# A change to a kernel

A Trainium2 kernel in Tile for eight cores. Each change is traced through the code before it is run; then its result is given, and at the end why.

## The inputs

From the reference program:

~~~python
D_MODEL = 2048
BATCH = 1
SEQ = 256
DEPTH = 2
NORM_EPS = 1e-6
MLSTM_HEADS = 8
MLSTM_DQK = D_MODEL // 16
MLSTM_DV = D_MODEL // 8
MLSTM_CHUNK = 64
SSD_D_INNER = D_MODEL
SSD_HEADDIM = 64
SSD_HEADS = SSD_D_INNER // SSD_HEADDIM
SSD_STATE = 128
SSD_GROUPS = 8
SSD_CONV = 4
SSD_CHUNK = 128
ATTN_HEADS = 16
ATTN_HEAD_DIM = D_MODEL // ATTN_HEADS
MOBA_BLOCK = 256
MOBA_TOPK = 3
MOBA_Q_CHUNK = 16
ROPE_THETA = 10000.0
D_FF = (8 * D_MODEL + 3 * 256 - 1) // (3 * 256) * 256
MLSTM_QK_W = MLSTM_HEADS * MLSTM_DQK
MLSTM_V_W = MLSTM_HEADS * MLSTM_DV
SSD_BC_W = SSD_GROUPS * SSD_STATE
SSD_XBC_W = SSD_D_INNER + 2 * SSD_BC_W
IN_SPLITS = (MLSTM_QK_W, MLSTM_QK_W, MLSTM_V_W, MLSTM_V_W, MLSTM_HEADS, MLSTM_HEADS,
             SSD_D_INNER, SSD_XBC_W, SSD_HEADS)
IN_COLS = sum(IN_SPLITS)
MIX_W = MLSTM_V_W + SSD_D_INNER
kernel_name = 'hybrid_mlstm_ssd_moba_block'
~~~

The reference program's inputs, by name, type and shape, before any split over the cores:

~~~text
x: bfloat16 [1, 256, 2048]
l0_norm_mix: bfloat16 [2048]
l0_w_in: bfloat16 [2048, 12336]
l0_mlstm_gate_bias: bfloat16 [16]
l0_mlstm_norm: bfloat16 [2048]
l0_ssd_conv_w: bfloat16 [4, 4096]
l0_ssd_conv_b: bfloat16 [4096]
l0_ssd_dt_bias: bfloat16 [32]
l0_ssd_a_log: bfloat16 [32]
l0_ssd_d: bfloat16 [32]
l0_ssd_norm: bfloat16 [2048]
l0_w_out: bfloat16 [4096, 2048]
l0_norm_ffn: bfloat16 [2048]
l0_ffn_gate: bfloat16 [2048, 5632]
l0_ffn_up: bfloat16 [2048, 5632]
l0_ffn_down: bfloat16 [5632, 2048]
l1_norm_mix: bfloat16 [2048]
l1_w_qkv: bfloat16 [2048, 6144]
l1_w_o: bfloat16 [2048, 2048]
l1_norm_ffn: bfloat16 [2048]
l1_ffn_gate: bfloat16 [2048, 5632]
l1_ffn_up: bfloat16 [2048, 5632]
l1_ffn_down: bfloat16 [5632, 2048]
final_norm: bfloat16 [2048]
~~~

## The kernel

This version passes the check below. Parts that the changes do not touch are left out, as marked.

~~~python
import numpy as np
import concourse.tile as tile
from concourse import mybir, bass
BF = mybir.dt.bfloat16
F32 = mybir.dt.float32
H16 = mybir.dt.float16
ALU = mybir.AluOpType
AF = mybir.ActivationFunctionType
AX = mybir.AxisListType
A8 = ("core_a", "core_b", "hbm")
EPS = 1e-6
HS = 2.0 ** -5
NEG = -1.0e30
GROUPS = [list(range(8))]
# ... lines 15 to 34 left out
def _rope_tables():
    half = 64
# ... lines 37 to 42 left out
def kernel(tc, ins, outs):
    nc = tc.nc
    V, S, P, T, SP = nc.vector, nc.scalar, nc.gpsimd, nc.tensor, nc.sync
    pid = SP.partition_id()
    vpid = V.partition_id()
    rope_dram = nc.inline_tensor(_rope_tables(), name="rope_tab")
    ET = mybir.EngineType
    with (
        tc.manual_schedule(engines={ET.PE, ET.Pool, ET.SP, ET.DVE, ET.Activation}),
        tc.sbuf_pool(name="wts", bufs=1) as wp,
        tc.sbuf_pool(name="cst", bufs=1) as cp,
        tc.sbuf_pool(name="xch", bufs=1) as xp,
        tc.sbuf_pool(name="wk", bufs=1) as wk,
        tc.psum_pool(name="acc", bufs=4) as pacc,
        tc.psum_pool(name="sm", bufs=4) as psm,
    ):
        def acc(shape, dt=F32, name="acc"):
            return pacc.tile(shape, dt, tag="acc", name=name)
        def sm(shape, dt=F32, name="sm"):
            return psm.tile(shape, dt, tag="sm", name=name)
        ident = cp.tile([128, 128], BF, name="ident")
        tri = cp.tile([128, 256], BF, name="tri")
        maskp = cp.tile([128, 2, 128], F32, name="maskp")
        maskb = cp.tile([128, 128], BF, name="maskb")
        ones = cp.tile([128, 128], BF, name="ones")
        onesf = cp.tile([128, 128], F32, name="onesf")
        identf = cp.tile([128, 128], F32, name="identf")
        identh = cp.tile([128, 128], H16, name="identh")
        mhalf = cp.tile([128, 2], F32, name="mhalf")
        P.memset(ident[:], 0.0)
        P.affine_select(out=ident[:], in_=ident[:], compare_op=ALU.not_equal, fill=1.0,
                        base=0, pattern=[[-1, 128]], channel_multiplier=1)
        V.memset(ones[:], 1.0)
        V.memset(onesf[:], 1.0)
        V.memset(mhalf[:], -0.5)
        P.memset(tri[:], 1.0)
        P.affine_select(out=tri[:, 0:128], in_=tri[:, 0:128], compare_op=ALU.is_ge, fill=0.0,
                        base=0, pattern=[[1, 128]], channel_multiplier=-1)
        P.memset(maskp[:], 0.0)
        P.affine_select(out=maskp[:], in_=maskp[:], compare_op=ALU.is_ge, fill=NEG,
                        base=0, pattern=[[0, 2], [1, 128]], channel_multiplier=-1)
# ... lines 84 to 89 stand in the diff
            i = eng.dma_start(out=out, in_=in_)
            if len(paced) >= depth:
                tc.add_manual_dep(i.ins, paced[-depth].ins.name,
                                  mybir.DependencyInfo(mybir.DependencyClass.Sync, mybir.DependencyReason.DATA),
                                  reason="pace")
            paced.append(i)
        def ldk(t, src, step=4, n=16, c=slice(None)):
            for k in range(0, n, step):
                ld(t[:, k:k + step, c], src[:, k:k + step])
        x = ins["x"]
        stg = xp.tile([128, 6, 2048], BF, name="stg", tag="hb")
        xn = [stg[:, 0], stg[:, 1]]
        sqj, sqj2 = stg[:, 2], stg[:, 3]
        xT = stg[:, 4:6].bitcast(H16).rearrange("p a (k t) -> p (a k) t", t=256)
        s0 = xp.tile([128, 8256], BF, name="s0", tag="mx")
        cdg = s0[:, 0:2048].rearrange("p (i f) -> p i f", i=16)
        wg = s0[:, 2048:2816].rearrange("p (k f) -> p k f", k=16)
        gst = wk.tile([48, 128], BF, name="gst")
        win = ins["l0_w_in"].rearrange("(k p) c -> p k c", p=128)
        cw = ins["l0_ssd_conv_w"]
        cb = ins["l0_ssd_conv_b"]
        xcut = (0, 512, 1280, 2048)
        for c0, c1 in zip(xcut, xcut[1:]):
            SP.dma_start(out=xn[0][:, c0:c1], in_=x[0, 0:128, c0:c1])
# ... lines 114 to 119 stand in the diff
        SP.dma_start(out=wg[:, :, 16:48], in_=win[:, :, 12304:12336])
        brow = cp.tile([1, 64], BF, name="brow")
        wv = wp.tile([128, 16, 256], BF, name="wv", tag="wa")
        wB = wp.tile([128, 16, 128], BF, name="wB", tag="d0")
        wC = wp.tile([128, 16, 128], BF, name="wC", tag="d1")
        wxs = wp.tile([128, 16, 256], BF, name="wxs", tag="wb")
        wq = wp.tile([128, 16, 128], BF, name="wq", tag="d2")
        wkk = wp.tile([128, 16, 128], BF, name="wkk", tag="d3")
        wo_ = wp.tile([128, 16, 256], BF, name="wo_", tag="wc")
        wz = wp.tile([128, 16, 256], BF, name="wz", tag="wd")
        def ld_in(w, c0, n, step):
            for k in range(0, 16, step):
                SP.dma_start(out=w[:, k:k + step], in_=win[:, k:k + step, bass.ds(pid * n + c0, n)])
        ld_in(wxs, 8208, 256, 4)
        SP.dma_start(out=brow[:, 0:16], in_=ins["l0_mlstm_gate_bias"][:].unsqueeze(0))
        SP.dma_start(out=brow[:, 16:48], in_=ins["l0_ssd_dt_bias"][:].unsqueeze(0))
# ... lines 136 to 148 stand in the diff
        for i, nm in enumerate(gains):
            SP.dma_start(out=gst[36 + 2 * i:38 + 2 * i, :], in_=ins[nm].rearrange("(i p) -> i p", p=128))
        ld_in(wkk, 1024, 128, 16)
        ld_in(wv, 2048, 256, 8)
        ld_in(wo_, 4096, 256, 8)
# ... lines 154 to 159 stand in the diff
            ld(wout[:, k:k + 4], wov[:, k:k + 4])
        CH = ((0, 256), (256, 512), (512, 704))
# ... lines 162 to 173 stand in the diff
            wdh = wp.tile([128, 4, 256], BF, name="wdh", tag="dh")
            for j in range(5):
                for r in range(0, 8, 4):
                    ld(wdn[j][:, r:r + 4], d[r:r + 4, j * 128:(j + 1) * 128, :].rearrange("r p c -> p r c"))
            for u in range(2):
                ld(wdh[u * 64:(u + 1) * 64, :, :],
                   d.rearrange("(q u) n c -> u n q c", u=2)[u, 640:704, :, :])
            return wdn, wdh
        load_gu(0, 0)
        depth = 2
        load_gu(0, 1)
        load_gu(0, 2)
        def rstd_col(out, ss, mult, eps):
            n = ss.shape[-1]
            V.tensor_scalar(out=out, in0=ss, scalar1=mult, scalar2=eps, op0=ALU.mult, op1=ALU.add)
            P.tensor_tensor(out=out, in0=out, in1=mhalf[:, 0:n], op=ALU.pow)
# ... lines 190 to 193 left out
        def rep_row(out_ps, col):
            T.matmul(out_ps, lhsT=onesf[:], rhs=diag(col)[:], start=True, stop=True)
        def rep2(name, cols):
            ps = sm([128, 256], name=name)
# ... lines 198 to 200 left out
        def run(ops, hook=None, at=0):
            for n, (o, l, r) in enumerate(ops):
                if n == at and hook is not None:
                    hook()
                T.matmul(o, lhsT=l, rhs=r, start=(n == 0), stop=(n == len(ops) - 1), skip_group_check=True)
        ssq = wk.tile([128, 2, 2], F32, name="ssq")
        sc0 = wk.tile([128, 2], F32, name="sc0")
        sc0b = wk.tile([128, 2], BF, name="sc0b")
        dgs = [wk.tile([128, 128], BF, name=f"dgs{b}") for b in range(2)]
        X1, XR = xcut[1], 2048 - xcut[1]
        S.activation(sqj[:, 0:X1], xn[0][:, 0:X1], AF.Square, accum_out=ssq[:, 0, 0:1])
        V.scalar_tensor_tensor(out=sqj2[:, 0:X1], in0=xn[1][:, 0:X1], scalar=1.0, in1=xn[1][:, 0:X1],
                               op0=ALU.mult, op1=ALU.mult, accum_out=ssq[:, 0, 1:2])
        rstd_col(sc0[:], ssq[:, 0, :], 1.0 / X1, EPS)
        V.tensor_copy(identf[:], ident[:])
        V.tensor_copy(identh[:], ident[:])
        V.tensor_copy(sc0b[:], sc0[:])
        for b in range(2):
            V.tensor_tensor(out=dgs[b][:], in0=ident[:], in1=sc0b[:, b:b + 1].to_broadcast([128, 128]), op=ALU.mult)
        gp = sm([128, 48], BF, name="gp")
# ... lines 221 to 226 stand in the diff
            for b in range(2):
                T.matmul(gps[b][:], lhsT=xT[:, k, b * 128:(b + 1) * 128], rhs=wg[:, k, :], start=(k == 0), stop=(k == 15))
        for k in range(16):
            pt = (acc if k % 3 == 2 else sm)([128, 256], name="pt")
            for b in range(2):
                T.matmul(pt[:, b * 128:(b + 1) * 128], lhsT=xn[b][:, k * 128:(k + 1) * 128], rhs=dgs[b][:], start=True, stop=True)
            if k % 2 == 0:
                S.activation(xT[:, k, :], pt[:], AF.Copy, scale=gmix[:, k:k + 1])
            else:
                V.tensor_scalar(out=xT[:, k, :], in0=pt[:], scalar1=gmix[:, k:k + 1], scalar2=None, op0=ALU.mult)
            if k >= 4:
                gate_mm(k - 4)
        S.activation(sqj[:, 0:XR], xn[0][:, X1:2048], AF.Square, accum_out=ssq[:, 1, 0:1])
        V.scalar_tensor_tensor(out=sqj2[:, 0:XR], in0=xn[1][:, X1:2048], scalar=1.0, in1=xn[1][:, X1:2048],
                               op0=ALU.mult, op1=ALU.mult, accum_out=ssq[:, 1, 1:2])
# ... lines 242 to 247 stand in the diff
        V.tensor_tensor(out=rs0[:], in0=rs0[:], in1=rt0[:], op=ALU.mult)
        for k in range(12, 16):
            gate_mm(k)
        bsb = cp.tile([128, 56], F32, name="bsb")
        rr = wk.tile([128, 256], F32, name="rr", tag="rr")
        rtrow = cp.tile([128, 256], F32, name="rtrow")
# ... lines 254 to 261 stand in the diff
                for n, f in hooks:
                    if n == k:
                        f()
                T.matmul(ps[:], lhsT=w[:, k, c0:c0 + 128], rhs=xT[:, k, :], start=(k == 0), stop=(k == 15))
            return ps
        def bias_rows():
            bp = sm([128, 56], name="bp")
            T.matmul(bp[:], lhsT=ones[0:1, :], rhs=brow[:, 0:56], start=True, stop=True)
# ... lines 270 to 283 stand in the diff
            V.tensor_copy(gcol[:, 36:48], gp[:, 36:48])
            V.tensor_scalar(out=gh[:], in0=gcol[:, 36:38], scalar1=0.5, scalar2=None, op0=ALU.mult)
        icol = wk.tile([128, 2], F32, name="icol")
        spl = wk.tile([128, 2, 5], F32, name="spl")
        ndh = wk.tile([128, 2, 6], BF, name="ndh")
        ndl = wk.tile([128, 2, 6], BF, name="ndl")
        hl = (ndh, ndl)
        def gates():
# ... lines 292 to 296 left out
            V.tensor_scalar(out=yg[:, :, 0:1], in0=g48[:, :, bass.ds(vpid + 8, 1)], scalar1=-1.0, scalar2=None, op0=ALU.mult)
            V.tensor_copy(yg[:, :, 1:5], g48[:, :, bass.ds(vpid * 4 + 16, 4)])
# ... lines 299 to 304 left out
            V.tensor_copy(icol[:], g48[:, :, bass.ds(vpid, 1)].rearrange("p b o -> p (b o)"))
# ... lines 306 to 311 left out
        def gates2(ygf, ab):
            V.scalar_tensor_tensor(out=spl[:].rearrange("p b r -> p (b r)"), in0=ygf, scalar=0.0, in1=ab[:],
                                   op0=ALU.max, op1=ALU.add)
            nd = wk.tile([128, 2, 5], F32, name="nd")
            V.tensor_copy(nd[:, :, 0:1], spl[:, :, 0:1])
            for b in range(2):
                V.tensor_tensor(out=nd[:, b, 1:5], in0=spl[:, b, 1:5], in1=expa[:], op=ALU.mult)
            V.tensor_copy(ndh[:, :, 0:5], nd[:])
            V.tensor_tensor(out=ndl[:, :, 0:5], in0=nd[:], in1=ndh[:, :, 0:5], op=ALU.subtract)
        cvo = wk.tile([128, 4, 256], H16, name="cvo")
        xpads = {}
        def conv_in(i, ps):
            xpads[i] = wk.tile([128, 260], H16, name="xpad", tag="xpad", bufs=2)
            V.memset(xpads[i][:, 0:3], 0.0)
            V.tensor_tensor(out=xpads[i][:, 3:259], in0=ps[:], in1=rr[:], op=ALU.mult)
        def conv(i):
            cps = sm([128, 256], name="cps")
            for j in range(4):
                T.matmul(cps[:], lhsT=cdg[:, i * 4 + j, :], rhs=xpads[i][:, j:j + 256], start=(j == 0), stop=(j == 3))
            th = wk.tile([128, 256], F32, name="th", tag="t256", bufs=6)
            ca = wk.tile([128, 256], F32, name="ca", tag="t256", bufs=6)
            S.activation(th[:], cps[:], AF.Tanh, scale=0.5, bias=cbh[:, i:i + 1])
            S.activation(ca[:], cps[:], AF.Identity, scale=0.5, bias=cbh[:, i:i + 1])
            V.scalar_tensor_tensor(out=cvo[:, i, :], in0=th[:], scalar=1.0, in1=ca[:], op0=ALU.add, op1=ALU.mult)
        ncol = wk.tile([128, 2, 5], F32, name="ncol")
        acol = wk.tile([128, 2], F32, name="acol")
        def cum_cols():
# ... lines 339 to 349 left out
        def cum_rows(ps, r, extra_i=False):
# ... lines 351 to 369 left out
        def ssd_decay(r):
            rp = sm([128, 256], name="rp")
            cum_rows(rp[:], r)
            decay(r, rp[:], lambda b, r=r: ncol[:, b, r:r + 1])
        emm = wk.tile([128, 2], F32, name="emm")
        def mlstm_decay():
# ... lines 376 to 397 left out
        def ssd_x():
            for b in range(2):
                tp = sm([128, 256], H16, name="tp")
# ... lines 401 to 422 left out
        def ssd_y():
# ... lines 424 to 449 left out
        xres = wk.tile([128, 2, 256], F32, name="xres")
        def y_stats():
            rstd_col(ry[:], sq_sums(sqy, "yst")[:], 1.0 / 256, EPS)
        def y_out(cc):
# ... lines 454 to 457 left out
            inc = cc.remote_dma_broadcast_einops(mxy, yT[:].rearrange("p j t -> p (j t)"),
                                                 remote_sem=cc.sems[2], repeat="R p f -> S p R f")
            cc.wait_inc(cc.sems[2], inc, acquire=[mxy])
        def m_num():
            nump = acc([128, 2, 256], name="nump")
            for j in range(2):
                T.matmul(nump[:, j, :], lhsT=v_sb[:, 0, j * 128:(j + 1) * 128], rhs=G[:, 0, 0:256], start=True, stop=False)
                T.matmul(nump[:, j, 128:256], lhsT=v_sb[:, 1, j * 128:(j + 1) * 128], rhs=G[:, 0, 256:384], start=False, stop=True)
            stp = sm([128, 4], name="stp")
            T.matmul(stp[:, 0:1], lhsT=G[:, 0, 0:128], rhs=ones[:, 0:1], start=True, stop=True)
            T.matmul(stp[:, 1:2], lhsT=G[:, 0, 128:256], rhs=ones[:, 0:1], start=True, stop=False)
            T.matmul(stp[:, 1:2], lhsT=G[:, 0, 256:384], rhs=ones[:, 0:1], start=False, stop=True)
            S.activation(sqm[:], nump[:], AF.Square)
# ... lines 471 to 473 left out
            V.tensor_scalar(out=den[:], in0=den[:], scalar1=EPS, scalar2=None, op0=ALU.mult)
            return nump
        def m_stats():
            stp2 = sq_sums(sqm, "stp2")
            V.scalar_tensor_tensor(out=rm[:], in0=stp2[:], scalar=1.0 / 256, in1=den[:], op0=ALU.mult, op1=ALU.add)
            P.tensor_tensor(out=rm[:], in0=rm[:], in1=mhalf[:], op=ALU.pow)
        def m_out(nump):
            rmp = rep2("rmp", rm)
            rms = wk.tile([128, 256], F32, name="rms", tag="t256", bufs=6)
# ... lines 483 to 486 left out
        def xres_in():
            for j in range(2):
                tp = sm([128, 256], BF, name="tp")
                for b in range(2):
                    T.transpose(tp[:, b * 128:(b + 1) * 128], xo[:, b, j * 128:(j + 1) * 128], ident[:])
# ... lines 492 to 506 stand in the diff
        p = proj(wz, 0, "p_z", [(2, ssd_x), (6, lambda: ssd_decay(3)), (12, lambda: ssd_decay(4))])
# ... lines 508 to 514 stand in the diff
        mxh = mx[:, 4096:8192].rearrange("p (h r f) -> p h r f", h=2, r=8)
        v_sb = wk.tile([128, 2, 256], H16, name="v_sb", tag="v")
        with tc.collective(replica_groups=GROUPS, shared_outs=[mx[:]], sems=3) as cc:
# ... lines 518 to 528 stand in the diff
            nump = None
            for h in range(2):
                t = slice(h * 128, (h + 1) * 128)
                ps = acc([128, 2, 128], name="p_o")
                for j in range(2):
# ... lines 534 to 545 stand in the diff
            for h, ps in enumerate((psA, ps)):
                t = slice(h * 128, (h + 1) * 128)
                t1 = wk.tile([128, 2, 128], F32, name="t1", tag="t256", bufs=6)
                V.tensor_tensor(out=t1[:], in0=ps[:], in1=rr[:, t].unsqueeze(1).to_broadcast([128, 2, 128]), op=ALU.mult)
                S.activation(t1[:], t1[:], AF.Tanh, scale=0.5)
                V.scalar_tensor_tensor(out=hm[:, h], in0=t1[:], scalar=1.0, in1=hq[:, :, t], op0=ALU.add, op1=ALU.mult)
                inc = cc.remote_dma_broadcast_einops(mxh[:, h], hm[:, h].rearrange("p j t -> p (j t)"),
                                                     remote_sem=cc.sems[h], repeat="R p f -> S p R f")
                cc.wait_inc(cc.sems[h], inc, acquire=[mxh[:, h]])
        down = {0: load_down(0)}
        wqkv = [wp.tile([128, 16, 256], BF, name=f"wqkv{i}", tag=t) for i, t in enumerate(("wc", "wb", "wd"))]
# ... lines 557 to 598 stand in the diff
        def get_stats(buf, h):
            t = slice(h * 128, (h + 1) * 128)
            rs = wk.tile([128, 1], F32, name="rsx", tag=f"rsx{h}", bufs=2)
            rstd_gathered(rs, buf, h)
            ps = sm([128, 128], name="rrh")
# ... lines 604 to 609 stand in the diff
            if h is None:
# ... lines 611 to 617 stand in the diff
            def stats(self, h):
# ... lines 619 to 635 stand in the diff
                gg = wk.tile([128, 256], F32, name="gg", tag="t256", bufs=6)
                th = wk.tile([128, 256], F32, name="thf", tag="t256", bufs=6)
                uu = wk.tile([128, 256], F32, name="uu", tag="t256", bufs=6)
# ... lines 639 to 645 stand in the diff
                    S.copy(hh[64:128], hh[0:64])
                inc = cc.remote_dma_broadcast_einops(hb[:, j], hh[:], remote_sem=cc.sems[j], repeat="R p f -> S p R f")
                cc.wait_inc(cc.sems[j], inc, acquire=[hb[:, j]])
            def rest(self, early, load_next):
                hb = xp.tile([128, 6, 8, 256], H16, name="hb", tag="hb")
                self.mm(0, 1)
                self.stats(1)
                with tc.collective(replica_groups=GROUPS, shared_outs=[hb[:]], sems=6) as cc:
                    for j in range(6):
                        if 0 < j < early:
                            self.mm(j, 1)
                        elif j >= early:
                            self.mm(j)
                        self.out(cc, hb, j)
# ... lines 660 to 666 stand in the diff
                ps = acc([128, 2, 256], name="dn")
                run([(ps[:, o, :], wdn[j][:, r, o * 128:(o + 1) * 128], hb[:, j, r, :])
                     for j in range(JF) for o in range(2) for r in range(8)])
# ... lines 670 to 676 stand in the diff
                    ops = [(ps[:, o, :], wdn[j][:, r, o * 128:(o + 1) * 128], hb[:, j, r, t])
                           for j in range(JF, 5) for o in range(2) for r in range(8)]
# ... lines 679 to 685 stand in the diff
            for h in range(2):
                t = slice(h * 128, (h + 1) * 128)
                ps = acc([128, 2, 128], name="wo")
                ops = []
                for o in range(2):
                    for k in range(16):
                        r, j = divmod(k, 2)
                        ops.append((ps[:, o, :], wout[:, 16 + k, o * 128:(o + 1) * 128], mxy[:, r, j * 256 + h * 128:j * 256 + (h + 1) * 128]))
                for o in range(2):
                    for k in range(16):
                        r, j = divmod(k, 2)
# ... lines 697 to 712 stand in the diff
        sc = float(128 ** -0.5)
        rsc = {}
        def rope_rows(h):
            t = slice(h * 128, (h + 1) * 128)
# ... lines 717 to 727 stand in the diff
            t = slice(h * 128, (h + 1) * 128)
            rot = wk.tile([128, 2, 128], F32, name="rot", tag="t256", bufs=6)
            t1 = wk.tile([128, 2, 128], F32, name="t1r", tag="t256", bufs=6)
            S.copy(rot[0:64], ps[64:128])
            S.copy(rot[64:128], ps[0:64])
            V.tensor_tensor(out=t1[:], in0=ps[:], in1=cs_[:, 0:1, t].to_broadcast([128, 2, 128]), op=ALU.mult)
            V.tensor_tensor(out=rot[:], in0=rot[:], in1=cs_[:, 1:2, t].to_broadcast([128, 2, 128]), op=ALU.mult)
            V.tensor_tensor(out=qk[:, i, :, t], in0=t1[:], in1=rot[:], op=ALU.add)
        def v_mm(b):
            ps = acc([128, 256], name="p_va")
            for k in range(16):
                T.matmul(ps[:], lhsT=xk(xg1, k, b), rhs=wqkv[2][:, k, :], start=(k == 0), stop=(k == 15))
            S.activation(va[:, b, :], ps[:], AF.Copy, scale=rsc[b][:])
        def scores(b):
            n = 128 * (b + 1)
            sp_ = sm([128, 2, 256], name="sp_")
            for hd in range(2):
                T.matmul(sp_[:, hd, 0:n], lhsT=qk[:, 1, hd, b * 128:(b + 1) * 128], rhs=qk[:, 0, hd, 0:n], start=True, stop=False)
                T.matmul(sp_[:, hd, b * 128:n], lhsT=ident[:], rhs=maskb[:], start=False, stop=True)
# ... lines 747 to 749 left out
            pe = wk.tile([128, 2, 256], H16, name="pe", tag="pe", bufs=2)
            l = wk.tile([128, 2], F32, name="lc", tag="lc", bufs=2)
            for hd in range(2):
                S.activation(pe[:, hd, 0:n], sp_[:, hd, 0:n], AF.Exp, scale=sc, bias=mxc[:, hd:hd + 1], accum_out=l[:, hd:hd + 1])
            V.reciprocal(l[:], l[:])
            V.tensor_tensor(out=pe[:, :, 0:n], in0=pe[:, :, 0:n], in1=l[:].unsqueeze(2).to_broadcast([128, 2, n]), op=ALU.mult)
            return pe
        def probs_t(b, pe):
            n = 128 * (b + 1)
            tp = sm([128, 2, 256], H16, name="tpp")
            for hd in range(2):
                for s in range(b + 1):
                    T.transpose(tp[:, hd, s * 128:(s + 1) * 128], pe[:, hd, s * 128:(s + 1) * 128], identh[:])
            pts = wk.tile([128, 2, 256], H16, name="pts", tag="sq", bufs=2)
            V.tensor_copy(pts[:, :, 0:n], tp[:, :, 0:n])
            return pts
        def pv_send(cc, sem, b, pts):
            ao = sm([128, 2, 128], name="ao")
            apay = wk.tile([128, 2, 128], H16, name="apay", tag="pay", bufs=2)
            for hd in range(2):
                for s in range(b + 1):
                    T.matmul(ao[:, hd, :], lhsT=va[:, s, hd * 128:(hd + 1) * 128], rhs=pts[:, hd, s * 128:(s + 1) * 128],
                             start=(s == 0), stop=(s == b))
            S.copy(apay[:], ao[:])
            inc = cc.remote_dma_broadcast_einops(at[:, b], apay[:].rearrange("p j t -> p (j t)"), remote_sem=sem, repeat="R p f -> S p R f")
            cc.wait_inc(sem, inc, acquire=[at[:, b]])
        def wo1_mm(h, hook=None, at_=0):
            ps = acc([128, 2, 128], name="wo1")
# ... lines 778 to 787 stand in the diff
        qk_out(1, 0, pq)
        v_mm(0)
# ... lines 790 to 840 stand in the diff
            ot = oth[:, h]
            V.tensor_scalar(out=ot[:, 0:4, :], in0=fx[:, h, 0:4, 0:256], scalar1=rs[:], scalar2=None, op0=ALU.mult)
            S.activation(ot[:, 4:8, :], fx[:, h, 4:8, 0:256], AF.Copy, scale=rs[:])
            for c in range(2):
                (SP if c == 0 else S).dma_start(
                    out=outs[0][0, h * 128:(h + 1) * 128, c * 1024:(c + 1) * 1024],
                    in_=ot[:, c * 4:(c + 1) * 4, :].rearrange("p r c -> p (r c)"))
~~~

## The check

Each version is built for the chip and then run in the instruction-level simulator with its race detector on. The run must end, and the outputs must be finite and agree with the reference within bounds. A version can fail by a data race, a semaphore race, a deadlock, NaN or inf, wrong values, a read of memory that it has not written, or a refusal by the build. The simulator fills memory that was never written with NaN and refuses most reads of bytes that still belong to an earlier tile. Tile gives a tile its slot at its first write; tiles of one tag take their slots in the order in which the code first writes them, while other ready work may be reordered; a deadlock over slots is found when the kernel is built. The race detector takes semaphore waits and drains, with what follows from them, as order. Queue order serves between TensorE's matmuls and transposes, except in the row-tile case below; on another engine it does not order a compute instruction's write after an earlier compute instruction's read, whatever the distance. It also counts as data races, when nothing orders them, two engines on one PSUM bank and 32-partition quadrant, reads included; two matmuls from different row tiles of one tiling mode into one bank and quadrant; and two Pool instructions in which different Q7 cores both read or both write the same 16 partitions, the cores being counted from each operand's start partition. A wait on an engine's compute instruction covers its earlier compute instructions. Most reads of SBUF or PSUM bytes last written under another tensor's name are refused, padding included.

## Change 1, to the kernel above

~~~diff
--- before.py
+++ after.py
@@ -84,6 +84,10 @@
         P.memset(maskb[:], 0.0)
         P.affine_select(out=maskb[:], in_=maskb[:], compare_op=ALU.is_ge, fill=NEG,
                         base=0, pattern=[[-1, 128]], channel_multiplier=1)
+        ppid = P.partition_id()
+        wps = acc([128, 512], name="wps")
+        for _ in range(11):
+            T.matmul(wps[:], lhsT=ones[:], rhs=ones[:].unsqueeze(1).to_broadcast([128, 4, 128]), start=True, stop=True)
         paced = []
         depth = 4
         def ld(out, in_, eng=SP):
@@ -114,6 +118,12 @@
             S.dma_start(out=xn[1][:, c0:c1], in_=x[0, 128:256, c0:c1])
             if c0 == 0:
                 SP.dma_start(out=gst[0:16, :], in_=ins["l0_norm_mix"].rearrange("(k p) -> k p", p=128))
+        P.dma_start(out=gst[16:24, :], in_=cw[:, bass.ds(ppid * 256, 256)].rearrange("j (i p) -> j i p", p=128))
+        P.dma_start(out=gst[24:28, :], in_=cw[:, bass.ds(ppid * 128 + 2048, 128)])
+        P.dma_start(out=gst[28:32, :], in_=cw[:, bass.ds(ppid * 128 + 3072, 128)])
+        P.dma_start(out=gst[32:34, :], in_=cb[bass.ds(ppid * 256, 256)].rearrange("(i p) -> i p", p=128))
+        P.dma_start(out=gst[34:35, :], in_=cb[bass.ds(ppid * 128 + 2048, 128)].unsqueeze(0))
+        P.dma_start(out=gst[35:36, :], in_=cb[bass.ds(ppid * 128 + 3072, 128)].unsqueeze(0))
         warm = wk.tile([128, 2], F32, name="warm")
         S.activation(warm[:], mhalf[:], AF.Exp)
         SP.dma_start(out=wg[:, :, 0:16], in_=win[:, :, 6144:6160])
@@ -136,13 +146,7 @@
         SP.dma_start(out=brow[:, 48:52], in_=ins["l0_ssd_a_log"][:].unsqueeze(0))
         SP.dma_start(out=brow[:, 52:56], in_=ins["l0_ssd_d"][:].unsqueeze(0))
         ld_in(wB, 10256, 128, 16)
-        SP.dma_start(out=gst[16:24, :], in_=cw[:, bass.ds(pid * 256, 256)].rearrange("j (i p) -> j i p", p=128))
-        SP.dma_start(out=gst[24:28, :], in_=cw[:, bass.ds(pid * 128 + 2048, 128)])
-        SP.dma_start(out=gst[28:32, :], in_=cw[:, bass.ds(pid * 128 + 3072, 128)])
         ld_in(wC, 11280, 128, 16)
-        SP.dma_start(out=gst[32:34, :], in_=cb[bass.ds(pid * 256, 256)].rearrange("(i p) -> i p", p=128))
-        SP.dma_start(out=gst[34:35, :], in_=cb[bass.ds(pid * 128 + 2048, 128)].unsqueeze(0))
-        SP.dma_start(out=gst[35:36, :], in_=cb[bass.ds(pid * 128 + 3072, 128)].unsqueeze(0))
         ld_in(wq, 0, 128, 16)
         ld_in(wz, 6160, 256, 8)
         gains = ["l0_mlstm_norm", "l0_ssd_norm", "l0_norm_ffn", "l1_norm_mix", "l1_norm_ffn", "final_norm"]
@@ -154,6 +158,8 @@
         xo = wk.tile([128, 2, 256], BF, name="xo")
         for b in range(2):
             SP.dma_start(out=xo[:, b, :], in_=x[0, b * 128:(b + 1) * 128, bass.ds(pid * 256, 256)])
+        rope = cp.tile([128, 512], F32, name="rope")
+        SP.dma_start(out=rope[:], in_=rope_dram[:, :])
         wout = wp.tile([128, 32, 256], BF, name="wout")
         wov = ins["l0_w_out"].rearrange("(k p) c -> p k c", p=128)
         for k in (16, 20, 24, 28, 0, 4, 8, 12):
@@ -162,12 +168,10 @@
         gu = {}
         def load_gu(l, c):
             c0, c1 = CH[c]
-            ts = []
-            for nm in ("gate", "up"):
-                t = wp.tile([128, 16, c1 - c0], BF, name=f"w{nm}{c}", tag=f"{nm}{c}")
-                ldk(t, ins[f"l{l}_ffn_{nm}"].rearrange("(k p) c -> p k c", p=128)[:, :, c0:c1])
-                ts.append(t)
-            gu[l, c] = ts
+            t = wp.tile([128, 2, 16, c1 - c0], BF, name=f"gu{c}", tag=f"gu{c}")
+            for i, nm in enumerate(("gate", "up")):
+                ldk(t[:, i], ins[f"l{l}_ffn_{nm}"].rearrange("(k p) c -> p k c", p=128)[:, :, c0:c1])
+            gu[l, c] = t
         def load_down(l):
             d = ins[f"l{l}_ffn_down"].rearrange("(r q) c -> r q c", r=8)
             wdn = [wp.tile([128, 8, 256], BF, name=f"wdn{j}", tag=f"d{j}") for j in range(5)]
@@ -221,6 +225,16 @@
         T.transpose(gp[:, 0:16], gst[0:16, :], ident[0:16, 0:16])
         gmix = cp.tile([128, 16], F32, name="gmix")
         V.tensor_copy(gmix[:], gp[:, 0:16])
+        gcol = cp.tile([128, 48], F32, name="gcol")
+        cbh = cp.tile([128, 4], F32, name="cbh")
+        def conv_cols():
+            T.transpose(gp[:, 0:36], gst[0:36, :], ident[0:36, 0:36])
+            V.tensor_copy(gcol[:, 0:36], gp[:, 0:36])
+            V.tensor_scalar(out=cbh[:], in0=gcol[:, 32:36], scalar1=0.5, scalar2=None, op0=ALU.mult)
+            for i in range(4):
+                for j in range(4):
+                    c = 16 + (j * 2 + i if i < 2 else (8 + j if i == 2 else 12 + j))
+                    V.tensor_scalar(out=cdg[:, i * 4 + j, :], in0=ident[:], scalar1=gcol[:, c:c + 1], scalar2=None, op0=ALU.mult)
         g48 = wk.tile([128, 2, 48], F32, name="g48")
         gps = [acc([128, 48], name=f"ps_g{b}") for b in range(2)]
         def gate_mm(k):
@@ -242,6 +256,7 @@
         rt0 = wk.tile([128, 2], F32, name="rt0")
         V.tensor_tensor(out=rt0[:], in0=ssq[:, 0, :], in1=ssq[:, 1, :], op=ALU.add)
         rstd_col(rt0[:], rt0[:], 1.0 / 2048, EPS)
+        conv_cols()
         rs0 = wk.tile([128, 2], F32, name="rs0")
         V.tensor_copy(sc0[:], sc0b[:])
         V.reciprocal(rs0[:], sc0[:])
@@ -254,8 +269,6 @@
         rtcol = cp.tile([128, 2], F32, name="rtcol")
         expa = cp.tile([128, 4], F32, name="expa")
         dcol = cp.tile([128, 2], F32, name="dcol")
-        gcol = cp.tile([128, 48], F32, name="gcol")
-        cbh = cp.tile([128, 4], F32, name="cbh")
         def proj(w, c0, name, hooks=()):
             ps = acc([128, 256], name=name)
             for k in range(16):
@@ -270,14 +283,6 @@
             V.tensor_copy(bsb[:], bp[:])
         def rows_rr():
             S.copy(rr[:], rep2("rrp", rs0)[:])
-        def conv_cols():
-            T.transpose(gp[:, 0:36], gst[0:36, :], ident[0:36, 0:36])
-            V.tensor_copy(gcol[:, 0:36], gp[:, 0:36])
-            V.tensor_scalar(out=cbh[:], in0=gcol[:, 32:36], scalar1=0.5, scalar2=None, op0=ALU.mult)
-            for i in range(4):
-                for j in range(4):
-                    c = 16 + (j * 2 + i if i < 2 else (8 + j if i == 2 else 12 + j))
-                    V.tensor_scalar(out=cdg[:, i * 4 + j, :], in0=ident[:], scalar1=gcol[:, c:c + 1], scalar2=None, op0=ALU.mult)
         gh = cp.tile([128, 2], F32, name="gh")
         def gain_cols():
             T.transpose(gp[:, 0:48], gst[:], ident[0:48, 0:48])
@@ -492,15 +497,14 @@
                 S.copy(xres[:, j, :], tp[:])
             V.tensor_copy(rtcol[:], rt0[:])
             S.copy(rtrow[:], rep2("rrp2", rt0)[:])
-        p = proj(wxs, 0, "p_xs0", [(8, rows_rr), (12, bias_rows)])
+        p0 = proj(wxs, 0, "p_xs0")
+        p1 = proj(wxs, 128, "p_xs1", [(2, rows_rr), (8, bias_rows)])
+        conv_in(0, p0)
         gy = gates()
-        conv_in(0, p)
-        p = proj(wxs, 128, "p_xs1", [(0, conv_cols), (15, lambda: conv(0))])
-        conv_in(1, p)
-        gates2(*gy)
-        p = proj(wB, 0, "p_B", [(8, lambda: conv(1)), (14, cum_cols)])
+        conv_in(1, p1)
+        p = proj(wB, 0, "p_B", [(2, lambda: conv(0)), (10, lambda: conv(1)), (15, lambda: gates2(*gy))])
         conv_in(2, p)
-        p = proj(wC, 0, "p_C", [(4, lambda: ssd_decay(1)), (10, lambda: conv(2))])
+        p = proj(wC, 0, "p_C", [(4, cum_cols), (8, lambda: conv(2)), (12, lambda: ssd_decay(1))])
         conv_in(3, p)
         p = proj(wq, 0, "p_q", [(4, lambda: ssd_decay(2)), (10, lambda: conv(3))])
         V.tensor_tensor(out=qT[:], in0=p[:], in1=rr[:], op=ALU.mult)
@@ -508,7 +512,7 @@
         z_out(0, p)
         p = proj(wz, 128, "p_z", [(2, ssd_g), (8, gain_cols)])
         z_out(1, p)
-        p = proj(wkk, 0, "p_k", [(2, mlstm_decay), (12, ssd_y)])
+        p = proj(wkk, 0, "p_k", [(2, mlstm_decay), (8, xres_in), (14, ssd_y)])
         V.tensor_tensor(out=kT[:], in0=p[:], in1=rr[:], op=ALU.mult)
         mx = xp.tile([128, 8256], H16, name="mx", tag="mx")
         mxy = mx[:, 0:4096].rearrange("p (r f) -> p r f", r=8)
@@ -518,11 +522,11 @@
             for b in range(2):
                 ps = acc([128, 256], name="ps_v")
                 for k in range(16):
-                    if (b, k) == (0, 8):
+                    if (b, k) == (0, 14):
                         mlstm_g()
-                    if (b, k) == (0, 12):
+                    if (b, k) == (0, 15):
                         y_stats()
-                    if (b, k) == (1, 12):
+                    if (b, k) == (1, 14):
                         y_out(cc)
                     T.matmul(ps[:], lhsT=xT[:, k, b * 128:(b + 1) * 128], rhs=wv[:, k, :], start=(k == 0), stop=(k == 15))
                 S.activation(v_sb[:, b, :], ps[:], AF.Copy, scale=rs0[:, b:b + 1])
@@ -534,12 +538,10 @@
                     for k in range(16):
                         if (h, j, k) == (0, 0, 8):
                             nump = m_num()
-                        if (h, j, k) == (0, 1, 10):
+                        if (h, j, k) == (0, 1, 8):
                             m_stats()
-                        if (h, j, k) == (1, 0, 10):
+                        if (h, j, k) == (1, 1, 0):
                             m_out(nump)
-                        if (h, j, k) == (1, 1, 0):
-                            xres_in()
                         T.matmul(ps[:, j, :], lhsT=wo_[:, k, j * 128:(j + 1) * 128], rhs=xT[:, k, t], start=(k == 0), stop=(k == 15))
                     if (h, j) == (0, 1):
                         psA = ps
@@ -557,42 +559,44 @@
         wqv = ins["l1_w_qkv"].rearrange("(k p) c -> p k c", p=128)
         for i in (1, 0, 2):
             ldk(wqkv[i], wqv[:, :, bass.ds(pid * 256 + i * 2048, 256)])
-        rope = cp.tile([128, 512], F32, name="rope")
-        SP.dma_start(out=rope[:], in_=rope_dram[:, :])
         wo1 = wp.tile([128, 16, 256], BF, name="wo1", tag="wa")
         ldk(wo1, ins["l1_w_o"].rearrange("(k p) c -> p k c", p=128))
         def add_part(ps, mul=1.0):
             V.scalar_tensor_tensor(out=xres[:], in0=ps, scalar=mul, in1=xres[:], op0=ALU.mult, op1=ALU.add)
-        def scaled(h, ps, mul=1.0):
+        def scaled(h, ps, out, gofs, mul=1.0):
             t = slice(h * 128, (h + 1) * 128)
+            sq = wk.tile([128, 2, 128], BF, name="sqx", tag="sqx", bufs=2)
             V.scalar_tensor_tensor(out=xres[:, :, t], in0=ps[:], scalar=mul, in1=xres[:, :, t], op0=ALU.mult, op1=ALU.add)
-            xs = wk.tile([128, 2, 128], F32, name="xs", tag="t256", bufs=6)
-            V.tensor_tensor(out=xs[:], in0=xres[:, :, t], in1=rtrow[:, t].unsqueeze(1).to_broadcast([128, 2, 128]), op=ALU.mult)
-            return xs
-        def put_sum(pay, st):
+            S.activation(sq[:], xres[:, :, t], AF.Square)
+            for o in range(2):
+                V.scalar_tensor_tensor(out=out[:, o * 128:(o + 1) * 128], in0=xres[:, o, t], scalar=gcol[:, gofs + o:gofs + o + 1],
+                                       in1=rtrow[:, t], op0=ALU.mult, op1=ALU.mult)
+            return sq
+        def put_sum(pay, sq, h):
+            st = sm([128, 1], name="st")
+            for o in range(2):
+                T.matmul(st[:], lhsT=sq[:, o, :], rhs=ones[:, 0:1], start=(o == 0), stop=(o == 1))
             m = wk.tile([128, 1], F32, name="m", tag="m", bufs=2)
-            V.tensor_scalar(out=m[:], in0=st[:], scalar1=1.0 / 256, scalar2=None, op0=ALU.mult)
+            V.tensor_scalar(out=m[:], in0=st[:], scalar1=rsq[:, h:h + 1], scalar2=None, op0=ALU.mult)
             V.tensor_copy(pay[:, 256:257], m[:])
             V.tensor_tensor(out=pay[:, 257:258], in0=m[:], in1=pay[:, 256:257], op=ALU.subtract)
+        rsq = wk.tile([128, 2], F32, name="rsq")
+        def set_rsq(h):
+            V.scalar_tensor_tensor(out=rsq[:, h:h + 1], in0=rtcol[:, h:h + 1], scalar=1.0 / 256, in1=rtcol[:, h:h + 1],
+                                   op0=ALU.mult, op1=ALU.mult)
+        set_rsq(0)
+        set_rsq(1)
         def rstd_gathered(rs, buf, h):
             e = wk.tile([128, 1], F32, name="e", tag="e", bufs=2)
-            V.scalar_tensor_tensor(out=e[:], in0=rtcol[:, h:h + 1], scalar=EPS, in1=rtcol[:, h:h + 1], op0=ALU.mult, op1=ALU.mult)
+            V.tensor_scalar(out=e[:], in0=rsq[:, h:h + 1], scalar1=256.0 * EPS, scalar2=None, op0=ALU.mult)
             V.reduce_sum(rs[:], buf[:, h, :, 256:258], axis=AX.XY)
             V.scalar_tensor_tensor(out=rs[:], in0=rs[:], scalar=1.0 / 8, in1=e[:], op0=ALU.mult, op1=ALU.add)
             P.tensor_tensor(out=rs[:], in0=rs[:], in1=mhalf[:, 0:1], op=ALU.pow)
         def finish_half(cc, sem, buf, h, ps, gofs, mul=1.0):
             pay = wk.tile([128, 258], H16, name="pay", tag="pay", bufs=2)
-            sq = wk.tile([128, 2, 128], H16, name="sqx", tag="sqx", bufs=2)
-            xs = scaled(h, ps, mul)
-            S.activation(sq[:], xs[:], AF.Square)
-            for o in range(2):
-                V.tensor_scalar(out=pay[:, o * 128:(o + 1) * 128], in0=xs[:, o, :],
-                                scalar1=gcol[:, gofs + o:gofs + o + 1], scalar2=None, op0=ALU.mult)
+            sq = scaled(h, ps, pay, gofs, mul)
             def send():
-                st = sm([128, 1], name="st")
-                for o in range(2):
-                    T.matmul(st[:], lhsT=sq[:, o, :], rhs=ones[:, 0:1], start=(o == 0), stop=(o == 1))
-                put_sum(pay, st)
+                put_sum(pay, sq, h)
                 inc = cc.remote_dma_broadcast_einops(buf[:, h], pay[:], remote_sem=sem, repeat="R p f -> S p R f")
                 cc.wait_inc(sem, inc, acquire=[buf[:, h]])
             return send
@@ -604,6 +608,7 @@
             rep_row(ps[:], rs[:])
             V.tensor_tensor(out=rtrow[:, t], in0=rtrow[:, t], in1=ps[:], op=ALU.mult)
             V.tensor_tensor(out=rtcol[:, h:h + 1], in0=rtcol[:, h:h + 1], in1=rs[:], op=ALU.mult)
+            set_rsq(h)
             return rs, ps
         def xk(buf, k, h=None):
             r, j = divmod(k, 2)
@@ -611,7 +616,7 @@
                 return buf[:, :, r, j * 128:(j + 1) * 128]
             return buf[:, h, r, j * 128:(j + 1) * 128]
         class Ffn:
-            def __init__(self, l, buf, names):
+            def __init__(self, l, buf):
                 self.l, self.buf = l, buf
                 self.ps = {}
                 self.rrf = wk.tile([128, 256], F32, name="rrf", tag="rr")
@@ -619,17 +624,20 @@
                 _, ps = get_stats(self.buf, h)
                 S.copy(self.rrf[:, h * 128:(h + 1) * 128], ps[:])
             def mm(self, j, h=None, hook=None, at=12):
-                n = 128 if j < 5 else 64
                 if j not in self.ps:
                     self.ps[j] = acc([128, 2, 256], name="gu")
-                ps = self.ps[j]
-                c, o = divmod(j, 2)
-                for wi, w in enumerate(gu[self.l, c]):
-                    out = ps[0:n, wi, :] if h is None else ps[0:n, wi, h * 128:(h + 1) * 128]
+                ps, w = self.ps[j], gu[self.l, j // 2]
+                o = (j % 2) * 128
+                t = slice(0, 256) if h is None else slice(h * 128, (h + 1) * 128)
+                if j == 5:
+                    lhs = [(ps[:, 0, t], lambda k: w[:, :, k, 128:192])]
+                else:
+                    lhs = [(ps[:, wi, t], lambda k, wi=wi: w[:, wi, k, o:o + 128]) for wi in range(2)]
+                for wi, (out, lt) in enumerate(lhs):
                     for k in range(16):
                         if wi == 0 and k == at and hook is not None:
                             hook()
-                        T.matmul(out, lhsT=w[:, k, o * 128:o * 128 + n], rhs=xk(self.buf, k, h), start=(k == 0), stop=(k == 15))
+                        T.matmul(out, lhsT=lt(k), rhs=xk(self.buf, k, h), start=(k == 0), stop=(k == 15))
             def out(self, cc, hb, j):
                 n = 128 if j < 5 else 64
                 ps, rrf = self.ps.pop(j), self.rrf
@@ -639,7 +647,8 @@
                 hh = wk.tile([128, 256], H16, name="hh", tag="hh", bufs=3)
                 V.scalar_tensor_tensor(out=gg[0:n], in0=ps[0:n, 0, :], scalar=0.5, in1=rrf[0:n], op0=ALU.mult, op1=ALU.mult)
                 S.activation(th[0:n], gg[0:n], AF.Tanh)
-                V.scalar_tensor_tensor(out=uu[0:n], in0=ps[0:n, 1, :], scalar=HS, in1=rrf[0:n], op0=ALU.mult, op1=ALU.mult)
+                up, ru = (ps[:, 1, :], rrf[:]) if j < 5 else (ps[64:128, 0, :], rrf[64:128])
+                V.scalar_tensor_tensor(out=uu[0:n], in0=up, scalar=HS, in1=ru, op0=ALU.mult, op1=ALU.mult)
                 V.scalar_tensor_tensor(out=gg[0:n], in0=th[0:n], scalar=1.0, in1=gg[0:n], op0=ALU.add, op1=ALU.mult)
                 V.tensor_tensor(out=hh[0:n], in0=gg[0:n], in1=uu[0:n], op=ALU.mult)
                 if n == 64:
@@ -660,7 +669,7 @@
                         if load_next and j % 2:
                             load_gu(self.l + 1, j // 2)
                 self.hb = hb
-            def down(self, finish):
+            def down(self, finish, send=None):
                 wdn, wdh = down[self.l]
                 hb = self.hb
                 JF = 2
@@ -670,7 +679,6 @@
                 add_part(ps[:], 1.0 / HS)
                 V.tensor_copy(hb[64:128, 5].rearrange("p (q u) t -> p q u t", u=2)[:, :, 0, :],
                               hb[64:128, 5].rearrange("p (q u) t -> p q u t", u=2)[:, :, 1, :])
-                send = None
                 for h in range(2):
                     t = slice(h * 128, (h + 1) * 128)
                     ps = acc([128, 2, 128], name="dnh")
@@ -679,7 +687,7 @@
                     ops += [(ps[:, o, :], wdh[:, q, o * 128:(o + 1) * 128], hb[:, 5, 2 * q, t]) for o in range(2) for q in range(4)]
                     run(ops, send, 20)
                     send = finish(h, ps)
-                send()
+                return send
         xg = xp.tile([128, 2, 8, 258], H16, name="xg", tag="xg")
         with tc.collective(replica_groups=GROUPS, shared_outs=[xg[:]], sems=2) as cc:
             send = None
@@ -697,16 +705,11 @@
                         ops.append((ps[:, o, :], wout[:, k, o * 128:(o + 1) * 128], mxh[:, h, r, j * 128:(j + 1) * 128]))
                 run(ops, send, 20)
                 send = finish_half(cc, cc.sems[h], xg, h, ps, 40)
-            send()
-        f0 = Ffn(0, xg, None)
-        f0.mm(0, 0)
+            f0 = Ffn(0, xg)
+            f0.mm(0, 0, send)
         f0.mm(1, 0)
         f0.stats(0)
         f0.rest(2, True)
-        xg1 = xp.tile([128, 2, 8, 258], H16, name="xg1", tag="xg")
-        with tc.collective(replica_groups=GROUPS, shared_outs=[xg1[:]], sems=2) as cc:
-            f0.down(lambda h, ps: finish_half(cc, cc.sems[h], xg1, h, ps, 42, 1.0 / HS))
-        down[1] = load_down(1)
         cs_ = wk.tile([128, 2, 256], F32, name="cs_", tag="sz")
         qk = wk.tile([128, 2, 2, 256], H16, name="qk", tag="og")
         va = wk.tile([128, 2, 256], H16, name="va", tag="v")
@@ -717,11 +720,14 @@
             rsc[h], ps = get_stats(xg1, h)
             V.tensor_tensor(out=cs_[:, :, t], in0=rope[:].rearrange("p (c t) -> p c t", c=2)[:, :, t],
                             in1=ps[:].unsqueeze(1).to_broadcast([128, 2, 128]), op=ALU.mult)
-        def qk_mm(i, h):
+        def qk_mm(i, h, hooks=()):
             w = wqkv[1 - i]
             ps = acc([128, 2, 128], name="p_qk")
             for hd in range(2):
                 for k in range(16):
+                    for n, f in hooks:
+                        if n == hd * 16 + k:
+                            f()
                     T.matmul(ps[:, hd, :], lhsT=w[:, k, hd * 128:(hd + 1) * 128], rhs=xk(xg1, k, h), start=(k == 0), stop=(k == 15))
             return ps
         def qk_out(i, h, ps):
@@ -778,10 +784,15 @@
             run([(ps[:, o, :], wo1[:, k, o * 128:(o + 1) * 128], at[:, h, k // 2, (k % 2) * 128:(k % 2 + 1) * 128])
                  for o in range(2) for k in range(16)], hook, at_)
             return ps
+        xg1 = xp.tile([128, 2, 8, 258], H16, name="xg1", tag="xg")
+        with tc.collective(replica_groups=GROUPS, shared_outs=[xg1[:]], sems=2) as cc:
+            send = f0.down(lambda h, ps: finish_half(cc, cc.sems[h], xg1, h, ps, 42, 1.0 / HS))
+            pk = qk_mm(0, 0, [(12, send)])
+        depth = 3
+        down[1] = load_down(1)
         mx1 = xp.tile([128, 8256], H16, name="mx1", tag="mx")
         at = mx1[:, 0:4096].rearrange("p (h r f) -> p h r f", h=2, r=8)
         xg2 = mx1[:, 4096:8224].rearrange("p (h r f) -> p h r f", h=2, r=8)
-        pk = qk_mm(0, 0)
         pq = qk_mm(1, 0)
         rope_rows(0)
         qk_out(0, 0, pk)
@@ -790,51 +801,46 @@
         peA = scores(0)
         pk = qk_mm(0, 1)
         rope_rows(1)
-        qk_out(0, 1, pk)
         with tc.collective(replica_groups=GROUPS, shared_outs=[at, xg2], sems=4) as cc:
-            ptA = probs_t(0, peA)
-            pq = qk_mm(1, 1)
+            pt = {}
+            def tA():
+                pt[0] = probs_t(0, peA)
+            def tB():
+                pt[1] = probs_t(1, peB)
+            pq = qk_mm(1, 1, [(6, tA), (16, lambda: pv_send(cc, cc.sems[0], 0, pt[0]))])
+            qk_out(0, 1, pk)
             qk_out(1, 1, pq)
-            pv_send(cc, cc.sems[0], 0, ptA)
             v_mm(1)
             peB = scores(1)
-            psA = wo1_mm(0)
+            psA = wo1_mm(0, tB, 28)
             sendA = finish_half(cc, cc.sems[2], xg2, 0, psA, 44)
-            ptB = probs_t(1, peB)
+            pv_send(cc, cc.sems[1], 1, pt[1])
             sendA()
-            pv_send(cc, cc.sems[1], 1, ptB)
-            f1 = Ffn(1, xg2, None)
-            f1.mm(0, 0)
             psB = wo1_mm(1)
             sendB = finish_half(cc, cc.sems[3], xg2, 1, psB, 44)
-            f1.mm(1, 0, hook=sendB, at=14)
+            f1 = Ffn(1, xg2)
+            f1.mm(0, 0, hook=sendB)
+        f1.mm(1, 0)
+        f1.stats(0)
         f1.mm(2, 0)
-        f1.stats(0)
         f1.rest(3, False)
         fx = xp.tile([128, 2, 8, 258], H16, name="fx", tag="mx")
         oth = xp.tile([128, 2, 8, 256], BF, name="oth", tag="xg")
         def finish_out(cc, h, ps, gofs, mul):
             pay = wk.tile([128, 258], H16, name="payo", tag="pay", bufs=2)
-            xs_ = wk.tile([128, 2, 128], H16, name="xs_", tag="xs_", bufs=2)
-            sq = wk.tile([128, 2, 128], H16, name="sqx", tag="sqx", bufs=2)
-            xs = scaled(h, ps, mul)
-            S.activation(sq[:], xs[:], AF.Square)
-            for o in range(2):
-                V.tensor_scalar(out=xs_[:, o, :], in0=xs[:, o, :], scalar1=gcol[:, gofs + o:gofs + o + 1], scalar2=None, op0=ALU.mult)
+            xs_ = wk.tile([128, 256], H16, name="xs_", tag="xs_", bufs=2)
+            sq = scaled(h, ps, xs_, gofs, mul)
             def send():
                 tp = sm([128, 256], H16, name="tpo")
                 for o in range(2):
-                    T.transpose(tp[:, o * 128:(o + 1) * 128], xs_[:, o, :], identh[:])
-                st = sm([128, 1], name="st")
-                for o in range(2):
-                    T.matmul(st[:], lhsT=sq[:, o, :], rhs=ones[:, 0:1], start=(o == 0), stop=(o == 1))
-                put_sum(pay, st)
+                    T.transpose(tp[:, o * 128:(o + 1) * 128], xs_[:, o * 128:(o + 1) * 128], identh[:])
                 S.copy(pay[:, 0:256], tp[:])
+                put_sum(pay, sq, h)
                 inc = cc.remote_dma_broadcast_einops(fx[:, h], pay[:], remote_sem=cc.sems[h], repeat="R p f -> S p R f")
                 cc.wait_inc(cc.sems[h], inc, acquire=[fx[:, h]])
             return send
         with tc.collective(replica_groups=GROUPS, shared_outs=[fx[:]], sems=2) as cc:
-            f1.down(lambda h, ps: finish_out(cc, h, ps, 46, 1.0 / HS))
+            f1.down(lambda h, ps: finish_out(cc, h, ps, 46, 1.0 / HS))()
         for h in range(2):
             rs = wk.tile([128, 1], F32, name="rsf", tag="rsf", bufs=2)
             rstd_gathered(rs, fx, h)
~~~

### Trace

1. Hunks in order.
   - Start: `wps` (tag acc) takes 11 matmuls; `ppid` is added.
   - Six `gst` loads move from SP to Pool.
   - The `rope` load moves earlier.
   - Gate and up weights become one tile per chunk, tag `gu{c}`.
   - `gcol`, `cbh` and `conv_cols` move before the last gate matmuls.
   - The projection hooks shift; `p0` and `p1` are both held.
   - `xres_in` moves into `p_k`; `mlstm_g`, `y_stats`, `y_out`, `m_stats` and `m_out` shift.
   - `scaled`, `put_sum` and `rstd_gathered` are rewritten around `rsq`.
   - `mm(5)` packs gate and up into one matmul; `out` reads partitions 64 to 127.
   - The last `send` of the `xg`, `xg1` and `xg2` half pairs runs inside the next matmul group.
   - The attention order changes, and `finish_out` is rewritten.

2. `wps`. The output is [128,512] fp32, 2048 bytes, one bank. The operand `ones[:].unsqueeze(1).to_broadcast([128, 4, 128])` streams 512 columns, and `ones` is filled by `V.memset(ones[:], 1.0)` earlier. Does a multi-dimensional moving operand against a flat output fit? `xk(..., None)` already gives [128,2,128] against 256 flat columns. All 11 writes are TensorE instructions, in queue order, and nothing reads the bank.

3. Pool loads. `gst` rows 16:24, 24:28, 28:32, 32:34, 34:35 and 35:36 cover 16 to 35 exactly; rows 0:16 come from SP. Could the transpose meet an unwritten row? `conv_cols` transposes `gst[0:36, :]`, after all of these in program order, so Tile makes it wait on every one. No transpose or PSUM operand is involved, so the Trainium skill's rule that Pool DMAs are software generated forbids nothing here. `ppid` is taken on the issuing engine.

4. `conv_cols` early. `gp[:, 0:36]` is rewritten after `V.tensor_copy(gmix[:], gp[:, 0:16])`; that WAR is tracked on the tile. `cdg` is s0 columns 0:2048 and `wg` is 2048:2816, disjoint. `gcol` columns 36:48 are filled later by `gain_cols`, before gofs 40.

5. acc slots. Is there a cycle with four slots? First writes run: `wps`, the k=2 `pt`, `gps` 0 and 1 at k=4, later `pt`s, then `p0` and `p1`. With `gps` unread until the gates (those lines are left out), the live set is gps0, gps1, p0, p1: exactly 4. The hooks in `p1`, `rows_rr` and `bias_rows`, take `sm`. `p_B` needs a fifth slot; `conv_in(0, p0)` frees p0 after `rr`, made by `rows_rr` at k=2 of p1, before p_B on TensorE. Nothing on that path needs p_B, so it drains.

6. Convolutions. `xpad` has 2 buffers: 0 and 1 are written after p1, `conv(0)` and `conv(1)` read them at k=2 and 10 of p_B, and `conv_in(2)` follows p_B. `conv(2)` is at k=8 of p_C, `conv_in(3)` after it, `conv(3)` at k=10 of p_q. `ssd_x` comes in p_z, after all four. `gates2` (p_B, 15) precedes `cum_cols` (p_C, 4), which precedes `ssd_decay(1)` (12).

7. `xres_in` at k=8 of p_k needs `xo` (loaded), `rt0` and `sm` tiles, each drained by ScalarE. It writes `rtcol` and `rtrow`, and `set_rsq(0)` and `set_rsq(1)` stand later. `m_stats` at (0,1,8) follows `m_num`; `m_out` at (1,1,0) precedes the final `hq` read. Live acc tiles there are nump, psA and ps: three. Bodies of some hooks are left out.

8. Gate/up tile. Chunk widths are 256, 256 and 192; bytes per partition are 2·16·n·2, equal to the two old tiles. `load_gu(1, j//2)` runs after odd j, when both j values of that chunk are done: j=1 frees gu0, j=3 gu1, j=5 gu2.

9. `mm(5)`. `w[:, :, k, 128:192]` is [128,2,64]: 128 stationary columns, gate in 0:64 and up in 64:128. Columns 128:192 of chunk 2 are channels 640 to 704, as before. The output `ps[:, 0, t]` has 128 partitions. Is a two-run stationary operand legal? Partitions come from dim 0 and later dims step within the row, which the Trainium skill's SBUF page allows; the whole pattern stays inside the tile. The skill's fast-weight-load notes speak of column steps only and do not settle a two-run pattern.

10. `out(5)`. `up` is `ps[64:128, 0, :]` in PSUM, `ru` is `rrf[64:128]` in SBUF, output `uu[0:64]`. Could the mixed quadrants hang VectorE? The skill's hang needs two SBUF tensor inputs in different quadrants; here only one is in SBUF, and both inputs start at 64. `rrf` is written on all 128 rows by `stats`. `ps[:, 1]` is unwritten for j=5 and no longer read.

11. Arithmetic of `rsq`. `rsq` = rt²/256. `put_sum` gives Σx²·rt²/256, the former mean of (x·rt)². `e` = rsq·256·EPS = rt²·EPS, as before. `get_stats` calls `set_rsq(h)` after updating `rtcol`, so the next stage sees the new value. For h=1 the send may follow, but it reads column 1 only. `sq` in bf16 keeps the exponent range of fp32; rounding averages over the row. `pay` gets xres·gain·rt, the same product.

12. Send inside `f0.mm(0, 0, send)`. The first 12 matmuls read `xg[:, 0]`, acquired in half 0's send, run at 20 of half 1's group. Can cores wait on each other? Half 0's send needs nothing of half 1 on any core, so every core reaches hook 12. `rest` reads half 1 after its `wait_inc`. `f0.down` then `qk_mm(0, 0, [(12, send)])` repeats this with xg1[:, 0].

13. Attention. At n=6 `tA` transposes peA; at n=16 `pv_send` uses `pt[0]`, set at 6, and `va[:, 0]` from `v_mm(0)`. `qk_out(0, 1, pk)` follows rope_rows(1); pk and pq hold two acc banks. `wo1_mm(0, tB, 28)` waits for `at[:, 0]`, sent before; `tB` has peB. Semaphores 0 to 3 each serve one send. `pay` order is apay0, payA, apay1, payB over two slots; apay1 waits on the finished first broadcast only. `f1.mm(0, 0, hook=sendB)` reads xg2[:, 0] after sendA.

14. PSUM grouping. `wo1` sets start only at n=0; o=1 finds cleared bits and overwrites. The hooks passed to `run` write other `sm` banks, so no bits are disturbed.

15. `finish_out`: `pay[:, 0:256]` comes from ScalarE and 256:258 from `put_sum`; both precede the broadcast. `f1.down(...)()` sends the last half inside the collective. `depth = 3` only alters pacing.

16. The riskiest new access is the packed j=5 pair: its write covers all 128 partitions, and `up, ru` both start at 64. Next is the four-deep acc use, closed by `conv_in(0, p0)`. No fault was found; the forecast is a pass, with doubt left for the two-run weight operand and the unprinted hook bodies.

Verdict before the run: it passes the check (chance of passing: 80 in 100).

### Result

The version was refused by the build.

~~~text
AssertionError: matmul: the stationary operand (lhsT) lowers to [[6144, 128], [3072, 2], [1, 64]], which must be a [K, M] pattern with exactly one free dimension (got 3 dims including the partition dim); slice or rearrange lhsT so its free dims merge (the compiler back end: "RHS AP can only have one free dimension")
~~~

## Trying a fix

The build refuses a stationary operand of [[6144, 128], [3072, 2], [1, 64]], because it may have only one free dimension. These numbers belong to chunk 2. `load_gu` makes `gu2` as [128, 2, 16, 192], so a partition row has 2·16·192 = 6144 elements and gate and up lie 16·192 = 3072 apart. In `mm`, the j == 5 line added by the change passes `w[:, :, k, 128:192]`: 2 runs of 64 columns that cannot merge. Step 9 asked about this operand and wrongly took it as legal. The repair is to make the 64 gate and 64 up columns of one k adjacent. Splitting the matmul would give up the packing, so the layout is mended instead: gate at 0, the up tail at 192:256, the up head at 256. The other printed weight operands slice one run.

~~~diff
--- before.py
+++ after.py
@@ -169,7 +169,13 @@
         def load_gu(l, c):
             c0, c1 = CH[c]
-            t = wp.tile([128, 2, 16, c1 - c0], BF, name=f"gu{c}", tag=f"gu{c}")
-            for i, nm in enumerate(("gate", "up")):
-                ldk(t[:, i], ins[f"l{l}_ffn_{nm}"].rearrange("(k p) c -> p k c", p=128)[:, :, c0:c1])
+            n = c1 - c0
+            nu = 2 * n - 256
+            t = wp.tile([128, 16, 2 * n], BF, name=f"gu{c}", tag=f"gu{c}")
+            g = ins[f"l{l}_ffn_gate"].rearrange("(k p) c -> p k c", p=128)
+            u = ins[f"l{l}_ffn_up"].rearrange("(k p) c -> p k c", p=128)
+            ldk(t, g[:, :, c0:c1], c=slice(0, n))
+            ldk(t, u[:, :, c0:c0 + nu], c=slice(256, 2 * n))
+            if nu < n:
+                ldk(t, u[:, :, c0 + nu:c1], c=slice(n, 256))
             gu[l, c] = t
         def load_down(l):
@@ -631,7 +637,7 @@
                 t = slice(0, 256) if h is None else slice(h * 128, (h + 1) * 128)
                 if j == 5:
-                    lhs = [(ps[:, 0, t], lambda k: w[:, :, k, 128:192])]
+                    lhs = [(ps[:, 0, t], lambda k: w[:, k, 128:256])]
                 else:
-                    lhs = [(ps[:, wi, t], lambda k, wi=wi: w[:, wi, k, o:o + 128]) for wi in range(2)]
+                    lhs = [(ps[:, wi, t], lambda k, wi=wi: w[:, k, wi * 256 + o:wi * 256 + o + 128]) for wi in range(2)]
                 for wi, (out, lt) in enumerate(lhs):
                     for k in range(16):
~~~

Every gate and up operand becomes one run of 128 columns; for j = 5 it is 128:256, gate channels 640 to 704 followed by the up ones. The tile keeps its bytes: 16·384 elements for chunk 2. Each chunk 2 load gains four DMAs with 128-byte runs, far below the descriptor limit. Slot order is unchanged. The refusal came before scheduling, so a slot cycle or race in the moved hooks, some with unprinted bodies, may still show. Chance of passing: 72 in 100.

The patched version passed the check.

The pass confirms that one-run operands satisfy the builder and that the moved hooks and merged tiles hold together under the check; it proves no hunk alone, and the patched version was not run on a chip. The patch cures the fault and keeps the packed `j == 5` matmul. It gives up the separate gate and up axis of the tile and adds four loads per layer for chunk 2. No other printed place needs mending.

## Why change 1 failed

The rule that decides the case is the builder's own: a stationary operand is a [K, M] pattern with exactly one free dimension. Without a DoubleRow `perf_mode`, two free dims pass only where they merge; for the two here, the outer step would have to equal the inner step times the inner count. The Trainium skill's SBUF page describes operands with several step pairs in general; the rule for the stationary operand is narrower.

Before the change, gate and up had separate tiles, and each matmul took `w[:, k, o * 128:o * 128 + n]`, a single run.

On a chip. The build refuses this version, so no program exists and nothing reaches a chip.

The trace in hindsight. Step 9 went wrong. It asked "Is a two-run stationary operand legal?" and leaned on the Trainium skill's SBUF page. That page says which partitions an operand reaches, and meeting its rule does not lift the builder's narrower one for the stationary operand. Steps 9 and 16 voiced doubt about the two-run pattern, yet the forecast was a pass.

The shape could be worked out from the tile's dimensions before the run. Step 2's multi-dimensional example concerned `rhs`, the moving operand, so it supported nothing here.

Step 8's byte count and step 9's placing of gate in columns 0:64 and up in 64:128 hold, and the patched version keeps both.

To carry over. When a change packs two weight slices into one matmul, write out the stationary operand's step and count pairs and check that its free dims merge into one; a moving operand with several free dims is no evidence for it.
